# A change to a kernel

A Trainium2 kernel in Tile. Each change is traced through the code before it is run; then its result is given, and at the end why.

## The inputs

From the reference program:

~~~python
D_MODEL = 1024
BATCH = 1
SEQ = 1024
DEPTH = 1
GRID_W = 64
N_HEADS = 8
HEAD_DIM = 64
ATTN_WIDTH = N_HEADS * HEAD_DIM
CONV_WIDTH = D_MODEL // 2
CONV_K = 3
WIN_ROWS_MAX = 8
WIN_COLS = 16
Q_COL_BLOCK = 16
KEY_COL_SPAN = 32
D_FF = 4 * D_MODEL
EPS = 1e-6
NEG_INF = -1e30
PROJ_SPLITS = [ATTN_WIDTH, ATTN_WIDTH, ATTN_WIDTH, CONV_WIDTH, CONV_WIDTH, CONV_WIDTH, D_MODEL]
PROJ_WIDTH = 3 * ATTN_WIDTH + 3 * CONV_WIDTH + 2 * D_MODEL
kernel_name = "hybrid_natten2d_shortconv_gated_encoder"
_drawn_inputs = setup_inputs
def setup_inputs(seed: int = 0) -> dict:
    key = jax.random.key(seed)
    ks = jax.random.split(key, 16)
    f32 = jnp.float32
    def nrm(k, shape, scale):
        return jax.random.normal(k, shape, f32) * scale
    return {
        "x": nrm(ks[0], (BATCH, SEQ, D_MODEL), 1.0),
        "norm1_g": 1.0 + nrm(ks[1], (DEPTH, D_MODEL), 0.02),
        "w_in": nrm(ks[2], (DEPTH, D_MODEL, PROJ_WIDTH), D_MODEL ** -0.5),
        "q_norm_g": 1.0 + nrm(ks[3], (DEPTH, HEAD_DIM), 0.02),
        "k_norm_g": 1.0 + nrm(ks[4], (DEPTH, HEAD_DIM), 0.02),
        "rpb": nrm(ks[5], (DEPTH, N_HEADS, 2 * WIN_ROWS_MAX - 1, 2 * WIN_COLS - 1), 0.5),
        "conv_w": nrm(ks[6], (DEPTH, CONV_K, CONV_WIDTH), CONV_K ** -0.5),
        "w_attn_branch": nrm(ks[7], (DEPTH, ATTN_WIDTH, D_MODEL), ATTN_WIDTH ** -0.5),
        "w_conv_branch": nrm(ks[8], (DEPTH, CONV_WIDTH, D_MODEL), CONV_WIDTH ** -0.5),
        "w_o": nrm(ks[9], (DEPTH, D_MODEL, D_MODEL), D_MODEL ** -0.5),
        "norm2_g": 1.0 + nrm(ks[10], (DEPTH, D_MODEL), 0.02),
        "w_mlp_in": nrm(ks[11], (DEPTH, D_MODEL, D_FF), D_MODEL ** -0.5),
        "w_mlp_out": nrm(ks[12], (DEPTH, D_FF, D_MODEL), D_FF ** -0.5),
    }
def setup_inputs(seed=0):
    import zlib
    import numpy as np
    out = dict(_drawn_inputs(seed))
    spreads = {}
    factors = {'norm1_g': 2.842, 'q_norm_g': 22.906, 'k_norm_g': 28.354, 'norm2_g': 12.19, 'rpb': 34.065}
    for name, (base, spread) in spreads.items():
        noise = np.random.default_rng([zlib.crc32(name.encode()), seed]).standard_normal(out[name].shape)
        drawn = base * np.exp(spread * noise) if base else spread * noise
        out[name] = __import__('jax').numpy.asarray(drawn.astype(out[name].dtype))
    for name, factor in factors.items():
        out[name] = (out[name] * factor).astype(out[name].dtype)
    return out
~~~

## The kernel

This version passes the check below.

~~~python
from contextlib import ExitStack
from itertools import islice
import numpy as np
import concourse.bass as bass
import concourse.tile as tile
from concourse import mybir
from concourse.bass_isa import ReduceOp
from concourse._compat import with_exitstack
F32 = mybir.dt.float32
F16 = mybir.dt.float16
I32 = mybir.dt.int32
AF = mybir.ActivationFunctionType
OP = mybir.AluOpType
AX = mybir.AxisListType.X
D = 1024
S = 1024
H = 8
HD = 64
FF = 4096
EPS = 1e-6
NEG = -1e30
EXP = 0x7F800000
def plan():
    def block(w, groups, per=2, tiles=8, first=0):
        return [(w, first + k, per, groups) for k in range(0, tiles, per)]
    p = [(("V", j), block("w_in", [(1024 + 256 * j, 256)], 4)) for j in range(2)]
    p += [(("Q", 0), block("w_in", [(0, 512)])), (("K", 0), block("w_in", [(512, 512)]))]
    p += [(("C", j), block("w_in", [(c + 128 * j, 128) for c in (2048, 2560, 1536)])) for j in range(4)]
    for j in range(4):
        p.append((("G", j), block("w_in", [(3072 + 256 * j, 256), (4096 + 256 * j, 256)])))
        p += [((k, j), block(w, [(256 * j, 256)], 4, 4)) for k, w in (("A", "w_a"), ("B", "w_b"))]
    p += [(("O", j), block("w_o", [(512 * j, 512)])) for j in range(2)]
    for j in range(9):
        if j < 8:
            p.append((("1", j), block("w_1", [(512 * j, 512)])))
        if j > 0:
            p.append((("2", j - 1), block("w_2", [(0, 1024)], 1, 4, 4 * (j - 1))))
    return p
@with_exitstack
def encoder_block(ctx: ExitStack, tc: tile.TileContext, x, weights, g1, gq, gk, rel, masks, conv_w, g2, out):
    nc = tc.nc
    V, A, G, T, SP = nc.vector, nc.scalar, nc.gpsimd, nc.tensor, nc.sync
    base = ctx.enter_context(tc.tile_pool(name="base", bufs=1))
    rawp = ctx.enter_context(tc.tile_pool(name="rawp", bufs=5))
    wsp = ctx.enter_context(tc.tile_pool(name="wsp", bufs=2))
    psum = ctx.enter_context(tc.tile_pool(name="psum", bufs=2, space=bass.MemoryType.PSUM))
    ctx.enter_context(tc.manual_schedule())
    def bank(tag):
        return psum.tile([128, 512], F32, name="ps_" + tag, tag=tag)
    def bank16(tag):
        return psum.tile([128, 1024], F16, name="ps16_" + tag, tag=tag)
    ring, rc = ["d", "s", "o", "t"], [0]
    def anybank():
        rc[0] += 1
        return bank(ring[rc[0] % 4])
    sc = base.tile([128, 512], F32, name="sc")
    sci = sc.bitcast(I32)
    area = {"keep": [0, 0, 128], "prep": [128, 128, 224], "tmp": [224, 224, 512]}
    def cols_of(kind, n):
        a = area[kind]
        if a[1] + n > a[2]:
            assert kind != "keep"
            a[1] = a[0]
        a[1] += n
        return slice(a[1] - n, a[1])
    def keep(n=1):
        return cols_of("keep", n)
    def tmp(n=1):
        return cols_of("tmp", n)
    def at(c, i, n=1):
        return slice(c.start + i, c.start + i + n)
    def mul(a, b, out=None):
        out = out or tmp(a.stop - a.start)
        V.tensor_tensor(sc[:, out], sc[:, a], sc[:, b], op=OP.mult)
        return out
    def pow2(mx, top, s, inv, floor=True):
        if floor:
            V.tensor_scalar(sc[:, mx], sc[:, mx], 1e-30, None, op0=OP.max)
            yield
        V.tensor_scalar(sci[:, inv], sci[:, mx], EXP, None, op0=OP.bitwise_and)
        yield
        V.tensor_scalar(sci[:, s], sci[:, inv], -1.0, float((254 + top) << 23), op0=OP.mult, op1=OP.add)
        V.tensor_scalar(sci[:, inv], sci[:, inv], 1.0, float(-top * (1 << 23)), op0=OP.mult, op1=OP.add)
        yield
    fg, bg = [], []
    def advance(g):
        try:
            next(g)
            return True
        except StopIteration:
            return False
    def step(n=1):
        for _ in range(n):
            for g in list(fg):
                if not advance(g):
                    fg.remove(g)
    def tick(n=1):
        for _ in range(n):
            while bg and not advance(bg[0]):
                bg.pop(0)
    def drain():
        while fg:
            step()
    def flush():
        while bg:
            tick()
            step()
    late = []
    def unit(mms, post=None, steps=0, ticks=0):
        for ps, l, r, a, b in mms:
            T.matmul(ps, l, r, start=a, stop=b)
        settle()
        if post:
            late.append(post)
        for i in range(max(steps, ticks)):
            if i < steps:
                step()
            if i < ticks:
                tick()
    def settle():
        while late:
            late.pop(0)()
    wpool = {"ws": wsp}
    loads, loaded, done, vhome = [], [0], [0], []
    def load_upto(n):
        while loaded[0] < min(n, len(loads)):
            ch, p, o = loads[loaded[0]]
            loaded[0] += 1
            t = rawp.tile([128, 1024], F32, name="raw")
            m = ch.widths[p][0] * ch.widths[p][1]
            SP.dma_start(t[:, :m], bass.AP(tensor=weights.tensor, offset=weights.offset + o, ap=[[m, 128], [1, m]]))
            ch.raw.append(t)
    class Chunk:
        def __init__(self, widths, tag="ws", rows=None, half=None):
            self.tag, self.rows, self.widths = tag, rows, widths
            self.raw, self.ready, self.half = [], rows is None, half
        def prep(self):
            n = len(self.widths)
            nk = sum(k for k, _ in self.widths)
            rm, a, b, s = (cols_of("prep", i) for i in (nk, 1, 1, 1))
            self.inv = keep()
            o = 0
            for p, (k, w) in enumerate(self.widths):
                V.tensor_reduce(sc[:, at(rm, o, k)], self.raw[p][:, :k * w].rearrange("p (k w) -> p k w", k=k),
                                axis=AX, op=OP.max, apply_absolute_value=True)
                o += k
                yield
            if self.rows is not None:
                while not self.ready:
                    yield
                mul(rm, self.rows, rm)
                yield
            V.tensor_reduce(sc[:, a], sc[:, rm], axis=AX, op=OP.max)
            G.partition_all_reduce(sc[:, b], sc[:, a], 128, ReduceOp.max)
            yield
            yield from pow2(b, 14, s, self.inv)
            if self.rows is not None:
                V.tensor_scalar(sc[:, rm], sc[:, self.rows], sc[:, s], None, op0=OP.mult)
                yield
            tot = sum(k * w for k, w in self.widths)
            if self.half is not None:
                if not self.half:
                    vhome.append(wsp.tile([128, 2, 2, tot], F16, name="w16_v", tag="ws"))
                self.parts = vhome[0][:, self.half]
            else:
                self.parts = wpool[self.tag].tile([128, 2, tot], F16, name="w16_" + self.tag, tag=self.tag)
            f = o = 0
            todo = []
            for p, (k, w) in enumerate(self.widths):
                if self.rows is None:
                    todo.append((p, [(0, k * w, s.start)], f))
                else:
                    todo.append((p, [(i * w, w, rm.start + o + i) for i in range(k)], f))
                f += k * w
                o += k
            prev = None
            for it in todo + [None]:
                if prev:
                    p, parts, f = prev
                    for o, m, c in parts:
                        V.scalar_tensor_tensor(self.parts[:, 1, f + o:f + o + m], self.raw[p][:, o:o + m],
                                               sc[:, c:c + 1], self.parts[:, 0, f + o:f + o + m],
                                               op0=OP.mult, op1=OP.subtract)
                    done[0] += 1
                    load_upto(done[0] + 5)
                if it:
                    p, parts, f = it
                    for o, m, c in parts:
                        A.activation(self.parts[:, 0, f + o:f + o + m], self.raw[p][:, o:o + m], AF.Copy,
                                     scale=sc[:, c:c + 1])
                prev = it
                yield
    def push(*chunks):
        for ch in chunks:
            bg.append(ch.prep())
    rowsA, rowsB, rowsM = keep(4), keep(4), keep(8)
    rowsH = [keep(4) for _ in range(8)]
    rows = {"A": lambda j: rowsA, "B": lambda j: rowsB, "O": lambda j: rowsM, "2": lambda j: rowsH[j]}
    chunks, offset = {}, 0
    for (kind, j), pieces in plan():
        ch = chunks[kind, j] = Chunk([(nk, sum(n for _, n in cs)) for _, _, nk, cs in pieces],
                                     {"A": "wa", "B": "wb"}.get(kind, "ws"),
                                     rows[kind](j) if kind in rows else None, j if kind == "V" else None)
        for p, (k, w) in enumerate(ch.widths):
            loads.append((ch, p, offset))
            offset += 128 * k * w
    cV, cConv, cG, cA, cB, cO, c1, c2 = ([chunks[k, j] for j in range(n)] for k, n in
                                         (("V", 2), ("C", 4), ("G", 4), ("A", 4), ("B", 4), ("O", 2), ("1", 8),
                                          ("2", 8)))
    cQ, cK = chunks["Q", 0], chunks["K", 0]
    pqk, pln = ExitStack(), ExitStack()
    wqk = pqk.enter_context(tc.tile_pool(name="pqk", bufs=2, side="right"))
    w1p = pln.enter_context(tc.tile_pool(name="pln", bufs=2, side="right"))
    xt = {}
    def load_x(b):
        xt[b] = w1p.tile([128, D], F32, name="xt", bufs=3)
        SP.dma_start(xt[b], x[b * 128:(b + 1) * 128, :])
    def bcast(dst, src, n):
        SP.dma_start(dst, bass.AP(tensor=src.tensor, offset=src.offset, ap=[[0, 128], [1, n]]))
    gt = w1p.tile([128, D], F32, name="gt", bufs=1)
    gqk = base.tile([128, 2, HD], F32, name="gqk")
    cw = base.tile([128, 4, 3], F32, name="cw")
    mk = base.tile([128, 2, 384], F32, name="mk")
    load_x(0)
    bcast(gt, g1, D)
    load_upto(2)
    load_x(1)
    load_upto(4)
    load_x(2)
    bcast(gqk[:, 0], gq, HD)
    bcast(gqk[:, 1], gk, HD)
    load_upto(5)
    SP.dma_start(cw, conv_w)
    SP.dma_start(mk, masks)
    idi = w1p.tile([128, 128], I32, name="idi", bufs=1)
    ident = base.tile([128, 128], F16, name="ident")
    G.iota(idi, pattern=[[1, 128]], base=0, channel_multiplier=-1)
    V.tensor_scalar(ident, idi, 0.0, None, op0=OP.is_equal)
    UT = base.tile([128, 2, 8, S], F16, name="uT", tag="U")
    QD = base.tile([128, 4, 2, 2, S], F16, name="qD", tag="Q")
    KD = base.tile([128, 8, S], F16, name="kD", tag="K")
    VT = base.tile([128, 8, 2, 512], F16, name="vT", tag="V")
    def gain(g, top, s, inv):
        m = tmp()
        V.tensor_reduce(sc[:, m], g, axis=AX, op=OP.max, apply_absolute_value=True)
        yield
        V.tensor_scalar(sc[:, m], sc[:, m], 2.0 ** -20, None, op0=OP.max)
        yield
        yield from pow2(m, top, s, inv, floor=False)
    def rstd(ss, n, y):
        k = ss.stop - ss.start
        v, q = tmp(k), tmp(k)
        V.tensor_scalar(sc[:, v], sc[:, ss], 1.0 / n, EPS, op0=OP.mult, op1=OP.add)
        A.activation(sc[:, q], sc[:, v], AF.Sqrt)
        yield
        V.reciprocal(sc[:, y], sc[:, q])
        yield
        V.scalar_tensor_tensor(sc[:, q], sc[:, y], -0.5, sc[:, y], op0=OP.mult, op1=OP.mult)
        yield
        mul(q, v, q)
        yield
        V.scalar_tensor_tensor(sc[:, y], sc[:, q], 1.5, sc[:, y], op0=OP.add, op1=OP.mult)
        yield
    def ln_vec(pool, xin, g, s, res, eng):
        us = pool.tile([128, D], F32, name="us")
        ss, y = tmp(), tmp()
        A.activation(us, xin, AF.Square, accum_out=sc[:, ss])
        yield
        yield from rstd(ss, D, y)
        mul(y, s, y)
        yield
        V.scalar_tensor_tensor(us, xin, sc[:, y], g, op0=OP.mult, op1=OP.mult)
        u16 = pool.tile([128, 2, D], F16, name="u16")
        A.activation(u16[:, 0], us, AF.Copy)
        yield
        eng.tensor_tensor(u16[:, 1], us, u16[:, 0], op=OP.subtract)
        res.append(u16)
    def ln_trans(u16, b, dst):
        for s in range(2):
            pt = bank16("t")
            for k in range(8):
                T.transpose(pt[:, k * 128:(k + 1) * 128], u16[:, s, k * 128:(k + 1) * 128], ident)
            o = dst[:, s, :, b * 128:(b + 1) * 128]
            i = pt.rearrange("p (k t) -> p k t", k=8)
            if s == 0:
                A.activation(o, i, AF.Copy)
            else:
                V.tensor_copy(o, i)
    PASSES = ((0, 0), (0, 1), (1, 0))
    def group(ps, pairs):
        return [(ps, l, r, i == 0, i == len(pairs) - 1) for i, (l, r) in enumerate(pairs)]
    def tok_mms(ps, act, b, ch, nk, w, c, n=512):
        return group(ps, [(act(sa, k)[:, b * 128:(b + 1) * 128], ch.parts[:, sw, k * w + c:k * w + c + n])
                          for k in range(nk) for sa, sw in PASSES])
    def ch_mms(ps, act, half, ch, nk, w, c):
        return group(ps, [(ch.parts[:, sw, k * w + c:k * w + c + 128], act(sa, k)[:, half * 512:half * 512 + 512])
                          for k in range(nk) for sw, sa in PASSES])
    actU = lambda s, k: UT[:, s, k]
    su, isu = keep(), keep()
    sgq, isgq, sgk, isgk = (keep() for _ in range(4))
    u16 = [[] for _ in range(8)]
    fg.append(gain(gt, 9, su, isu))
    fg.append(ln_vec(w1p, xt[0], gt, su, u16[0], G))
    step(5)
    push(cV[0])
    while fg:
        step(1)
        tick(1)
    fg.append(ln_vec(w1p, xt[1], gt, su, u16[1], G))
    ln_trans(u16[0][0], 0, UT)
    while bg:
        tick()
        step()
    drain()
    load_x(3)
    push(cV[1])
    fg.append(gain(gqk[:, 0], 11, sgq, isgq))
    fg.append(gain(gqk[:, 1], 11, sgk, isgk))
    def v_unit(b, j, steps, ticks):
        ps = bank("ds"[j])
        def post():
            hi, lo = (VT[:, b, s, 256 * j:256 * j + 256] for s in range(2))
            A.activation(hi, ps[:, :256], AF.Copy, scale=2.0 ** -20)
            V.scalar_tensor_tensor(lo, ps[:, :256], 2.0 ** -20, hi, op0=OP.mult, op1=OP.subtract)
        unit(tok_mms(ps[:, :256], actU, b, cV[j], 8, 256, 0, 256), post, steps, ticks)
    for b in range(8):
        if b + 2 < 8:
            fg.append(ln_vec(w1p, xt[b + 2], gt, su, u16[b + 2], G))
        v_unit(b, 0, 5, 4)
        if b == 1:
            flush()
            push(cQ)
            v_unit(0, 1, 2, 1)
        if b + 1 < 8:
            while not u16[b + 1]:
                step()
            ln_trans(u16[b + 1][0], b + 1, UT)
        if b >= 1:
            v_unit(b, 1, 5, 2)
        if b + 4 < 8:
            load_x(b + 4)
    drain()
    flush()
    pln.close()
    base2 = ctx.enter_context(tc.tile_pool(name="base2", bufs=1))
    BT = base2.tile([128, 2, 4, S], F16, name="bT", tag="B")
    pbias = ExitStack()
    wbias = pbias.enter_context(tc.tile_pool(name="pbias", bufs=2))
    cneg, cinv = keep(), keep()
    mul(isgq, isgk, cneg)
    mul(sgq, sgk, cinv)
    V.tensor_scalar(sc[:, cneg], sc[:, cneg], -0.125, None, op0=OP.mult)
    V.tensor_scalar(sc[:, cinv], sc[:, cinv], 8.0, None, op0=OP.mult)
    def bias_load(p):
        t = wbias.tile([128, 2, 3, 128], F32, name="bias")
        for r in range(16):
            o = (15 - r) * 8
            SP.dma_start(t[8 * r:8 * r + 8], rel[:, 2 * p:2 * p + 2, :, o:o + 128])
        m = wbias.tile([128, 2, 384], F32, name="biasm")
        return t, m
    def bias_make(t, m, e):
        te = t[:, e].rearrange("p b k -> p (b k)")
        V.scalar_tensor_tensor(te, te, sc[:, cinv], mk[:, 0], op0=OP.mult, op1=OP.add)
        G.tensor_tensor(m[:, e], te, mk[:, 1], op=OP.add)
    bias = {0: bias_load(0)}
    def qk_vec(ps, inv, g, sg, kind, res):
        qs = wqk.tile([128, 512], F32, name="qs", bufs=2)
        sq = wqk.tile([128, 512], F32, name="sq", bufs=1)
        A.activation(qs, ps, AF.Copy, scale=sc[:, inv])
        A.activation(sq, qs, AF.Square)
        yield
        ss, y = tmp(8), tmp(8)
        V.tensor_reduce(sc[:, ss], sq.rearrange("p (h d) -> p h d", h=8), axis=AX, op=OP.add)
        yield
        yield from rstd(ss, HD, y)
        V.tensor_scalar(sc[:, y], sc[:, y], sc[:, sg], None, op0=OP.mult)
        yield
        q3 = qs.rearrange("p (h d) -> p h d", h=8)
        V.tensor_tensor(q3, q3, sc[:, y][:, :, None].to_broadcast([128, 8, HD]), op=OP.mult)
        yield
        V.tensor_tensor(q3, q3, g[:, None, :].to_broadcast([128, 8, HD]), op=OP.mult)
        if kind == "q":
            t = wqk.tile([128, 2, 8, HD], F16, name="q16")
            hi, lo = t[:, 0], t[:, 1]
        else:
            t = wqk.tile([128, 8, 2, HD], F16, name="k16")
            hi, lo = t[:, :, 0], t[:, :, 1]
        A.activation(hi, q3, AF.Copy)
        yield
        V.tensor_tensor(lo, q3, hi, op=OP.subtract)
        res.append(t)
    def q_trans(t, b):
        pt = bank16("t")
        p4 = pt.rearrange("p (a s t) -> p a s t", a=4, s=2)
        for a in range(4):
            for s in range(2):
                T.transpose(p4[:, a, s], t[:, s, 2 * a:2 * a + 2].rearrange("p h d -> p (h d)"), ident)
        tok = slice(b * 128, (b + 1) * 128)
        def post():
            A.activation(QD[0:64, :, 0, :, tok], p4[0:64], AF.Copy)
            V.tensor_copy(QD[64:128, :, 1, :, tok], p4[64:128])
        late.append(post)
    def k_trans(t, b):
        pt = bank16("t")
        for h in range(8):
            T.transpose(pt[:, h * 128:(h + 1) * 128], t[:, h].rearrange("p s d -> p (s d)"), ident)
        late.append(lambda: A.activation(KD[:, :, b * 128:(b + 1) * 128],
                                         pt.rearrange("p (h t) -> p h t", h=8), AF.Copy))
    def dup():
        for a in range(4):
            SP.dma_start(QD[64:128, a, 0], QD[0:64, a, 0])
            SP.dma_start(QD[0:64, a, 1], QD[64:128, a, 1])
    q16 = {}
    todo = [("q", b) for b in range(8)] + [("k", b) for b in range(8)]
    def finish_qk(n):
        kind, b = todo[n]
        while not q16[n]:
            step()
        (q_trans if kind == "q" else k_trans)(q16.pop(n)[0], b)
    iqk = {}
    for n, (kind, b) in enumerate(todo):
        ch = cQ if kind == "q" else cK
        if b == 0:
            iqk[kind] = mul(isu, ch.inv, keep())
            push(cK if kind == "q" else cConv[0])
        ps = bank("do"[n % 2])
        q16[n] = []
        def post(ps=ps, kind=kind, n=n):
            fg.append(qk_vec(ps, iqk[kind], gqk[:, 0 if kind == "q" else 1], sgq if kind == "q" else sgk,
                             kind, q16[n]))
        unit(tok_mms(ps, actU, b, ch, 8, 512, 0), post, 6, 3)
        if n >= 3:
            finish_qk(n - 3)
        if n == 11:
            dup()
        if n in (5, 6):
            bias_make(*bias[0], n - 5)
        if b == 7:
            flush()
    settle()
    conv_ready = {}
    def conv_start(j):
        ch = cConv[j]
        ch.iv = mul(isu, ch.inv, keep())
        ch.cwj = cols_of("prep", 3)
        V.tensor_scalar(sc[:, ch.cwj], cw[:, j], sc[:, ch.iv], None, op0=OP.mult)
    conv_start(0)
    first = [bank("o"), bank("o")]
    for half in range(2):
        unit(ch_mms(first[half], actU, half, cConv[0], 8, 384, 0), None, 8, 0)
        finish_qk(13 + half)
    while not q16[15]:
        step()
    settle()
    finish_qk(15)
    settle()
    drain()
    pqk.close()
    p2 = ExitStack()
    w2p = p2.enter_context(tc.tile_pool(name="p2", bufs=2))
    def perm(t, half=None):
        v = t.rearrange("p (r b c) -> p b r c", r=16, b=8)
        return v if half is None else v[:, 4 * half:4 * half + 4]
    def conv_post(j, g, half, ps, d):
        ch = cConv[j]
        p3 = ps.rearrange("p (b r c) -> p b r c", b=4, r=16)
        if g == 0:
            if half == 0:
                d["z"] = w2p.tile([128, S + 2], F32, name="z", bufs=1)
                G.memset(d["z"][:, 0:1], 0.0)
                G.memset(d["z"][:, S + 1:S + 2], 0.0)
            A.activation(perm(d["z"][:, 1:S + 1], half), p3, AF.Copy, scale=sc[:, ch.iv])
            return
        if g == 1:
            zn = perm(d["z"][:, 1:S + 1], half)
            V.tensor_tensor(zn, p3, zn, op=OP.mult)
            if half == 1:
                d["cv"] = w2p.tile([128, S], F32, name="cv", bufs=1)
                conv_tail.append(conv_taps(ch, d))
            return
        while not d.get("taps"):
            yield
        cv = d["cv"]
        V.tensor_tensor(perm(cv, half), p3, perm(cv, half), op=OP.mult)
        if half == 1:
            conv_tail.append(conv_split(j, cv))
    def conv_taps(ch, d):
        z, cv, c = d["z"], d["cv"], ch.cwj
        A.activation(cv, z[:, 0:S], AF.Copy, scale=sc[:, at(c, 0)])
        yield
        for k in (1, 2):
            for o in (0, 512):
                t = w2p.tile([128, 512], F32, name="tap", bufs=1)
                G.tensor_scalar(t, z[:, k + o:k + o + 512], sc[:, at(c, k)], 1.0, op0=OP.mult, op1=OP.mult)
                G.tensor_tensor(cv[:, o:o + 512], cv[:, o:o + 512], t, op=OP.add)
                yield
        d["taps"] = True
    def conv_split(j, cv):
        ch = cConv[j]
        m, s, inv = tmp(), tmp(), tmp()
        V.tensor_reduce(sc[:, m], cv, axis=AX, op=OP.max, apply_absolute_value=True)
        yield
        yield from pow2(m, 14, s, inv)
        mul(inv, ch.iv, at(rowsB, j))
        G.tensor_scalar(cv, cv, sc[:, s], 1.0, op0=OP.mult, op1=OP.mult)
        yield
        bh, bl = (BT[:, w, j].rearrange("p (b r c) -> p b r c", b=8, r=16) for w in range(2))
        A.activation(bh, perm(cv), AF.Copy)
        yield
        G.tensor_tensor(bl, perm(cv), bh, op=OP.subtract)
    def conv_mms(first):
        for j in range(4):
            if j:
                flush()
                conv_start(j)
            push(cConv[j + 1] if j < 3 else cG[0])
            d = {}
            for g in range(3):
                for half in range(2):
                    if j == 0 and g == 0:
                        ps = first[half]
                    else:
                        ps = bank("d")
                        yield from ch_mms(ps, actU, half, cConv[j], 8, 384, 128 * g)
                    conv_q.append(conv_post(j, g, half, ps, d))
    conv_q, conv_live, conv_tail = [], [], []
    def conv_step(n):
        conv_live.extend(conv_q)
        conv_q.clear()
        while conv_live and not advance(conv_live[0]):
            conv_live.pop(0)
        for _ in range(n):
            if conv_tail and not advance(conv_tail[0]):
                conv_tail.pop(0)
    steps = [(p, i, e) for p in range(4) for i in range(8) for e in range(2)]
    N = len(steps)
    st, obank = {}, {}
    def rng(i):
        lo, hi = max(i - 1, 0), min(i + 1, 7)
        return lo, hi - lo + 1
    def at_qk(s):
        p, i, e = steps[s]
        lo, nb = rng(i)
        ps = bank("s")
        for w in range(2):
            T.matmul(ps[:, :nb * 128], QD[:, p, e, w, i * 128:(i + 1) * 128],
                     KD[:, 2 * p + e, lo * 128:(lo + nb) * 128], start=w == 0, stop=w == 1)
        st[s] = {"ps": ps, "n": nb * 128}
    def at_max(s):
        p, i, e = steps[s]
        d = st[s]
        t, m = bias[p]
        if 0 < i < 7:
            bm = m[:, e]
        else:
            bm = (t[:, e, 1:3] if i == 0 else t[:, e, 0:2]).rearrange("p b k -> p (b k)")
        z = d["z"] = w2p.tile([128, 384], F32, name="sz", bufs=3)
        d["mx"] = tmp()
        V.tensor_tensor_reduce(z[:, :d["n"]], d["ps"][:, :d["n"]], bm, sc[:, cneg], 3.0e38, OP.add, OP.min,
                               accum_out=sc[:, d["mx"]])
    def at_exp(s):
        d = st[s]
        d["sm"] = tmp()
        z = d["z"][:, :d["n"]]
        A.activation(z, z, AF.Exp, scale=-1.0, bias=sc[:, d["mx"]], accum_out=sc[:, d["sm"]])
    def at_recip(s):
        d = st[s]
        d["r"] = tmp()
        V.reciprocal(sc[:, d["r"]], sc[:, d["sm"]])
    def at_hi(s):
        d = st[s]
        n = d["n"]
        V.tensor_scalar(sc[:, d["r"]], sc[:, d["r"]], 2.0 ** 14, None, op0=OP.mult)
        d["P"] = w2p.tile([128, 2, 384], F16, name="P16", bufs=3)
        A.activation(d["P"][:, 0, :n], d["z"][:, :n], AF.Copy, scale=sc[:, d["r"]])
    def at_lo(s):
        d = st[s]
        n, P = d["n"], d["P"]
        V.scalar_tensor_tensor(P[:, 1, :n], d["z"][:, :n], sc[:, d["r"]], P[:, 0, :n],
                               op0=OP.mult, op1=OP.subtract)
    def at_trans(s):
        d = st[s]
        nb = d["n"] // 128
        pt = d["pt"] = bank16("t")
        for w in range(2):
            for k in range(nb):
                o = (w * nb + k) * 128
                T.transpose(pt[:, o:o + 128], d["P"][:, w, k * 128:(k + 1) * 128], ident)
    def at_evac(s):
        d = st[s]
        nb = d["n"] // 128
        PT = d["PT"] = w2p.tile([128, 2, 3, 128], F16, name="PT", bufs=4)
        A.activation(PT[:, :, :nb].rearrange("p s k t -> p s (k t)"),
                     d["pt"][:, :2 * nb * 128].rearrange("p (s k) -> p s k", s=2), AF.Copy)
    def at_pv(s):
        p, i, _ = steps[s]
        lo, nb = rng(i)
        if i % 4 == 0:
            obank[p] = bank("o")
        O = obank[p]
        seq = [(k, sp, sv) for k in range(nb) for sp, sv in PASSES]
        for n, (k, sp, sv) in enumerate(seq):
            for e in range(2):
                hd = (2 * p + e) * HD
                T.matmul(O[64 * e:64 * e + 64, (i % 4) * 128:(i % 4 + 1) * 128],
                         VT[:, lo + k, sv, hd:hd + HD], st[s + e]["PT"][:, sp, k],
                         start=n == 0, stop=n == len(seq) - 1)
        for e in range(2):
            del st[s + e]
    def at_out(s):
        p, i, _ = steps[s]
        if i % 4 == 3:
            O = obank[p]
            half = slice((i // 4) * 512, (i // 4 + 1) * 512)
            hi, lo_ = QD[:, p, 0, 0, half], QD[:, p, 0, 1, half]
            A.activation(hi, O, AF.Copy, scale=2.0 ** -14)
            V.scalar_tensor_tensor(lo_, O, 2.0 ** -14, hi, op0=OP.mult, op1=OP.subtract)
    conv = conv_mms(first)
    def emit(n):
        for ps, l, r, a, b in islice(conv, n):
            T.matmul(ps, l, r, start=a, stop=b)
    for k in range(N + 9):
        p, w = k // 16, k % 16
        if p < 3 and w == 3:
            bias[p + 1] = bias_load(p + 1)
        if p < 3 and w in (9, 11):
            bias_make(*bias[p + 1], (w - 9) // 2)
        ok = lambda d: 0 <= k - d < N
        if ok(0):
            at_qk(k)
        emit(4)
        if ok(2):
            at_recip(k - 2)
        if ok(3):
            at_lo(k - 3)
        if ok(5):
            at_evac(k - 5)
        if ok(2):
            at_hi(k - 2)
        if ok(1):
            at_max(k - 1)
        conv_step(2)
        tick(1)
        if ok(1):
            at_exp(k - 1)
        tick(1)
        if ok(4):
            at_trans(k - 4)
        emit(3 if k % 2 else 4)
        if k % 2 == 1 and ok(7):
            at_pv(k - 7)
        if k % 2 == 0 and ok(8):
            at_out(k - 8)
    emit(1000)
    while conv_live or conv_tail or conv_q:
        conv_step(1)
    flush()
    for k in range(4):
        V.tensor_scalar(sc[:, at(rowsA, k)], sc[:, cV[k // 2].inv], sc[:, isu], 2.0 ** 20, op0=OP.mult, op1=OP.mult)
    for ch in cA + cB:
        ch.ready = True
    p2.close()
    pbias.close()
    p3 = ExitStack()
    wpool["wa"] = wpool["wb"] = p3.enter_context(tc.tile_pool(name="wab", bufs=2))
    w3p = p3.enter_context(tc.tile_pool(name="p3", bufs=2))
    M = (base.tile([128, 8, S], F16, name="mH", tag="K"), base.tile([128, 8, S], F16, name="mL", tag="V"))
    push(cA[0], cB[0])
    actA = lambda s, k: QD[:, k, 0, s]
    actB = lambda s, k: BT[:, s, k]
    invG = {}
    def m_split(n, m, s):
        A.activation(M[0][:, n], m, AF.Copy, scale=sc[:, s])
        yield
        V.scalar_tensor_tensor(M[1][:, n], m, sc[:, s], M[0][:, n], op0=OP.mult, op1=OP.subtract)
    def m_done(n, m):
        mx, s = tmp(), tmp()
        V.tensor_reduce(sc[:, mx], m, axis=AX, op=OP.max, apply_absolute_value=True)
        yield
        yield from pow2(mx, 14, s, at(rowsM, n))
        yield from m_split(n, m, s)
    def gate_units(n, sg, post):
        j, cc = n // 2, (n % 2) * 128
        for g in range(2):
            for half in range(2):
                ps = anybank()
                def fin(ps=ps, g=g, half=half):
                    t = sg[g, half] = w3p.tile([128, 512], F32, name=f"sg{g}")
                    A.activation(t, ps, AF.Sigmoid, scale=sc[:, invG[j]])
                    post(g, half, t)
                unit(ch_mms(ps, actU, half, cG[j], 8, 512, 256 * g + cc), fin, 3, 3)
    def branch_units(n, post):
        j, cc = n // 2, (n % 2) * 128
        for g, act, ch in ((0, actA, cA[j]), (1, actB, cB[j])):
            for half in range(2):
                ps = anybank()
                unit(ch_mms(ps, act, half, ch, 4, 256, cc),
                     lambda ps=ps, g=g, half=half, ch=ch: post(g, half, ps, sc[:, ch.inv]), 2, 1)
    for n in range(8):
        j = n // 2
        if n % 2 == 0:
            if n:
                flush()
            invG[j] = mul(isu, cG[j].inv, keep())
        if n % 2 == 0 and 0 < n < 6 or n == 1:
            push(cG[j + 1], cA[j + 1], cB[j + 1])
        sg, y, mt = {}, {}, []
        def add(half, t, sg=sg, mt=mt):
            if not mt:
                mt.append(w3p.tile([128, S], F32, name="m", bufs=1))
            m = mt[0]
            V.tensor_tensor(m[:, half * 512:half * 512 + 512], sg[0, half], t, op=OP.add)
        if n < 7:
            gate_units(n, sg, lambda g, half, t: None)
            if n == 0:
                flush()
            def post(g, half, ps, iv, sg=sg, add=add):
                t = sg[g, half]
                V.scalar_tensor_tensor(t, ps, iv, t, op0=OP.mult, op1=OP.mult)
                if g == 1:
                    add(half, t)
            branch_units(n, post)
            late.append(lambda n=n, mt=mt: fg.append(m_done(n, mt[0])))
        else:
            flush()
            push(cO[0])
            tick(4)
            def post(g, half, ps, iv, y=y):
                y[g, half] = w3p.tile([128, 512], F32, name=f"y{g}")
                A.activation(y[g, half], ps, AF.Copy, scale=iv)
            branch_units(n, post)
            X1 = base.tile([128, 8, D], F32, name="x1", tag="Q")
            for b in range(8):
                SP.dma_start(X1[:, b], x[b * 128:(b + 1) * 128, :])
            settle()
            drain()
            s7 = tmp()
            def bound():
                mm, m2, mx = tmp(4), tmp(2), tmp()
                for g in range(2):
                    for half in range(2):
                        V.tensor_reduce(sc[:, at(mm, 2 * half + g)], y[g, half], axis=AX, op=OP.max,
                                        apply_absolute_value=True)
                yield
                V.tensor_tensor(sc[:, m2], sc[:, mm.start:mm.start + 4:2], sc[:, mm.start + 1:mm.start + 4:2],
                                op=OP.add)
                V.tensor_reduce(sc[:, mx], sc[:, m2], axis=AX, op=OP.max)
                yield from pow2(mx, 14, s7, at(rowsM, 7))
                for ch in cO:
                    ch.ready = True
            fg.append(bound())
            def post7(g, half, t, add=add):
                V.tensor_tensor(t, t, y[g, half], op=OP.mult)
                if g == 1:
                    add(half, t)
            gate_units(n, sg, post7)
            settle()
            fg.append(m_split(n, mt[0], s7))
    drain()
    flush()
    p3.close()
    p4 = ExitStack()
    w4p = p4.enter_context(tc.tile_pool(name="p4", bufs=2))
    g2t = w4p.tile([128, D], F32, name="g2t", bufs=1)
    bcast(g2t, g2, D)
    su2, isu2 = keep(), keep()
    fg.append(gain(g2t, 9, su2, isu2))
    U2 = base.tile([128, 2, 8, S], F16, name="u2T", tag="U")
    actM = lambda s, k: M[s][:, k]
    actU2 = lambda s, k: U2[:, s, k]
    push(cO[1])
    v16 = [[] for _ in range(8)]
    def proj(b, half, post=None):
        ps = anybank()
        def fin():
            o = X1[:, b, 512 * half:512 * half + 512]
            V.scalar_tensor_tensor(o, ps, sc[:, cO[half].inv], o, op0=OP.mult, op1=OP.add)
            if half:
                fg.append(ln_vec(w4p, X1[:, b], g2t, su2, v16[b], V))
        unit(tok_mms(ps, actM, b, cO[half], 8, 512, 0), fin, 6, 3)
    def trans2(b):
        while not v16[b]:
            step()
        ln_trans(v16[b][0], b, U2)
    for b in range(8):
        proj(b, 0)
    flush()
    push(c1[0])
    for b in range(8):
        proj(b, 1)
        if b >= 3:
            trans2(b - 3)
    flush()
    settle()
    Ht = {}
    def h_done(c, n, hh, r, mx, cc):
        s, inv, s2 = tmp(), tmp(), tmp()
        V.tensor_tensor(sc[:, at(mx, 0)], sc[:, at(mx, 0)], sc[:, at(mx, 1)], op=OP.max)
        yield
        yield from pow2(at(mx, 0), 6, s, inv)
        A.activation(hh[:, 0, n], r, AF.Square, scale=sc[:, s])
        mul(s, s, s2)
        mul(cc, inv, inv)
        yield
        mul(inv, inv, at(rowsH[c], n))
        V.scalar_tensor_tensor(r, r, sc[:, s2], r, op0=OP.mult, op1=OP.mult)
        yield
        V.tensor_tensor(hh[:, 1, n], r, hh[:, 0, n], op=OP.subtract)
    def mlp_in(c):
        ch = c1[c]
        cc = mul(isu2, ch.inv, keep())
        hh = (base if c % 3 < 2 else base2).tile([128, 2, 4, S], F16, name="hT", tag=("K", "V", "B")[c % 3])
        Ht[c] = hh
        for q in range(2):
            ns = (2 * q, 2 * q + 1)
            r = {}
            mx = {n: tmp(2) for n in ns}
            for half in range(2):
                for n in ns:
                    ps = anybank()
                    def post(n=n, half=half, ps=ps, r=r, mx=mx):
                        if not half:
                            r[n] = w4p.tile([128, S], F32, name="r", bufs=4)
                        V.tensor_scalar(r[n][:, half * 512:half * 512 + 512], ps, 0.0, None, op0=OP.max, op1=OP.max,
                                        accum_out=sc[:, at(mx[n], half)])
                        if half:
                            fg.append(h_done(c, n, hh, r[n], mx[n], cc))
                    unit(ch_mms(ps, actU2, half, ch, 8, 512, 128 * n), post, 5, 3)
                    if c == 0 and q == 0 and half == 0:
                        trans2(5 + n)
                        if n == 1:
                            trans2(7)
    def mlp_out(c, last=False):
        ch = c2[c]
        hh = Ht.pop(c)
        actH = lambda s, k: hh[:, s, k]
        for b in range(8):
            for half in range(2):
                ps = anybank()
                def post(b=b, half=half, ps=ps):
                    o = X1[:, b, half * 512:half * 512 + 512]
                    V.scalar_tensor_tensor(o, ps, sc[:, ch.inv], o, op0=OP.mult, op1=OP.add)
                    if last:
                        SP.dma_start(out[b * 128:(b + 1) * 128, half * 512:half * 512 + 512], o)
                unit(tok_mms(ps, actH, b, ch, 4, 1024, 512 * half), post, 2, 2)
    def finished(c):
        settle()
        drain()
        c2[c].ready = True
    push(c1[1])
    mlp_in(0)
    flush()
    for c in range(1, 8):
        finished(c - 1)
        push(c2[c - 1])
        mlp_in(c)
        flush()
        if c == 7:
            finished(7)
        push(c1[c + 1] if c < 7 else c2[7])
        mlp_out(c - 1)
        flush()
    mlp_out(7, True)
    settle()
    p4.close()
def _masks():
    r = np.arange(16)[:, None, None, None, None]
    c = np.arange(8)[None, :, None, None, None]
    bb = np.arange(3)[None, None, :, None, None]
    kr = np.arange(16)[None, None, None, :, None]
    kc = np.arange(8)[None, None, None, None, :]
    start = np.clip(r - 4, 0, 8)
    row = (kr >= start) & (kr < start + 8)
    rel = 8 * bb + kc - c
    colm = (rel >= 0) & (rel <= 15)
    full = (16, 8, 3, 16, 8)
    row, colm = (np.broadcast_to(a, full).reshape(128, 384) for a in (row, colm))
    return np.stack([np.where(a, 0.0, NEG) for a in (row, colm)], 1).astype(np.float32)
def kernel(x, norm1_g, w_in, q_norm_g, k_norm_g, rpb, conv_w, w_attn_branch, w_conv_branch, w_o,
           norm2_g, w_mlp_in, w_mlp_out):
    import concourse.bacc as bacc
    from concourse.bass_utils import run_bass_kernel_spmd
    a = {k: np.asarray(v) for k, v in dict(
        x=x, g1=norm1_g, w_in=w_in, gq=q_norm_g, gk=k_norm_g, conv_w=conv_w, w_a=w_attn_branch,
        w_b=w_conv_branch, w_o=w_o, g2=norm2_g, w_1=w_mlp_in, w_2=w_mlp_out).items()}
    x0 = a["x"][0]
    arrays = {"x": x0.reshape(16, 8, 8, D).transpose(1, 0, 2, 3).reshape(S, D)}
    arrays["weights"] = np.concatenate([
        np.concatenate([a[w][0][128 * k0:128 * (k0 + nk), c:c + n].reshape(nk, 128, n) for c, n in cs], 2)
        .transpose(1, 0, 2).reshape(-1) for _, pieces in plan() for w, k0, nk, cs in pieces])
    for k in ("g1", "gq", "gk", "g2"):
        arrays[k] = a[k][0]
    pad = np.zeros((H, 31, 31), np.float32)
    pad[:, 8:23] = np.asarray(rpb)[0]
    rel = np.empty((8, H, 3, 31, 8), np.float32)
    for c in range(8):
        for bb in range(3):
            o = 8 * bb - c + 7
            rel[c, :, bb] = pad[:, :, o:o + 8]
    arrays["rel"] = rel.reshape(8, H, 3, 248)
    arrays["masks"] = _masks()
    arrays["conv_w"] = a["conv_w"][0].reshape(3, 4, 128).transpose(2, 1, 0)
    arrays = {"in_" + k: np.ascontiguousarray(v) for k, v in arrays.items()}
    nc = bacc.Bacc("TRN2", target_bir_lowering=False, num_devices=1)
    args = {k[3:]: nc.dram_tensor(k, v.shape, mybir.dt.from_np(v.dtype), kind="ExternalInput").ap()
            for k, v in arrays.items()}
    args["out"] = nc.dram_tensor("out_y", (S, D), F32, kind="ExternalOutput").ap()
    with tile.TileContext(nc) as tc:
        encoder_block(tc, **args)
    r = run_bass_kernel_spmd(nc, [arrays], core_ids=[0])
    y = r.results[0]["out_y"].reshape(8, 16, 8, D).transpose(1, 0, 2, 3)
    return np.ascontiguousarray(y).reshape(1, S, D)
~~~

## The check

Each version is built for the chip and then run in the instruction-level simulator with its race detector on. The run must end, and the outputs must be finite and agree with the reference within bounds. A version can fail by a data race, a semaphore race, a deadlock, NaN or inf, wrong values, a read of memory that it has not written, or a refusal by the build. The simulator fills memory that was never written with NaN and refuses most reads of bytes that still belong to an earlier tile. Tile gives a tile its slot at its first write; tiles of one tag take their slots in the order in which the code first writes them, while other ready work may be reordered; a deadlock over slots is found when the kernel is built.

## Change 1, to the kernel above

~~~diff
--- before.py
+++ after.py
@@ -221,8 +221,14 @@
     gqk = base.tile([128, 2, HD], F32, name="gqk")
     cw = base.tile([128, 4, 3], F32, name="cw")
     mk = base.tile([128, 2, 384], F32, name="mk")
+    warm = tmp()
+    V.memset(sc[:, warm], 1.0)
+    A.activation(sc[:, warm], sc[:, warm], AF.Sqrt)
+    grow = w1p.tile([1, D], F32, name="grow", tag="us")
+    gcol = w1p.tile([128, 8], F32, name="gcol", bufs=1)
     load_x(0)
-    bcast(gt, g1, D)
+    SP.dma_start(grow, bass.AP(tensor=g1.tensor, offset=g1.offset, ap=[[D, 1], [1, D]]))
+    SP.dma_start(gcol, bass.AP(tensor=g1.tensor, offset=g1.offset, ap=[[8, 128], [1, 8]]))
     load_upto(2)
     load_x(1)
     load_upto(4)
@@ -236,13 +242,17 @@
     ident = base.tile([128, 128], F16, name="ident")
     G.iota(idi, pattern=[[1, 128]], base=0, channel_multiplier=-1)
     V.tensor_scalar(ident, idi, 0.0, None, op0=OP.is_equal)
+    G.partition_broadcast(gt, grow, 128)
     UT = base.tile([128, 2, 8, S], F16, name="uT", tag="U")
     QD = base.tile([128, 4, 2, 2, S], F16, name="qD", tag="Q")
     KD = base.tile([128, 8, S], F16, name="kD", tag="K")
     VT = base.tile([128, 8, 2, 512], F16, name="vT", tag="V")
-    def gain(g, top, s, inv):
+    def gain(g, top, s, inv, across=False):
         m = tmp()
         V.tensor_reduce(sc[:, m], g, axis=AX, op=OP.max, apply_absolute_value=True)
+        if across:
+            m, a = tmp(), m
+            G.partition_all_reduce(sc[:, m], sc[:, a], 128, ReduceOp.max)
         yield
         V.tensor_scalar(sc[:, m], sc[:, m], 2.0 ** -20, None, op0=OP.max)
         yield
@@ -261,7 +271,7 @@
         yield
         V.scalar_tensor_tensor(sc[:, y], sc[:, q], 1.5, sc[:, y], op0=OP.add, op1=OP.mult)
         yield
-    def ln_vec(pool, xin, g, s, res, eng):
+    def ln_vec(pool, xin, g, s, res, eng, bufs=3):
         us = pool.tile([128, D], F32, name="us")
         ss, y = tmp(), tmp()
         A.activation(us, xin, AF.Square, accum_out=sc[:, ss])
@@ -270,7 +280,7 @@
         mul(y, s, y)
         yield
         V.scalar_tensor_tensor(us, xin, sc[:, y], g, op0=OP.mult, op1=OP.mult)
-        u16 = pool.tile([128, 2, D], F16, name="u16")
+        u16 = pool.tile([128, 2, D], F16, name="u16", bufs=bufs)
         A.activation(u16[:, 0], us, AF.Copy)
         yield
         eng.tensor_tensor(u16[:, 1], us, u16[:, 0], op=OP.subtract)
@@ -299,19 +309,20 @@
     su, isu = keep(), keep()
     sgq, isgq, sgk, isgk = (keep() for _ in range(4))
     u16 = [[] for _ in range(8)]
-    fg.append(gain(gt, 9, su, isu))
-    fg.append(ln_vec(w1p, xt[0], gt, su, u16[0], G))
-    step(5)
+    def start_ln(b):
+        fg.append(ln_vec(w1p, xt[b], gt, su, u16[b], G))
+    start_ln(0)
+    fg.append(gain(gcol, 9, su, isu, True))
+    step(2)
     push(cV[0])
-    while fg:
-        step(1)
-        tick(1)
-    fg.append(ln_vec(w1p, xt[1], gt, su, u16[1], G))
+    tick()
+    while not u16[0]:
+        step()
+    start_ln(1)
     ln_trans(u16[0][0], 0, UT)
     while bg:
         tick()
         step()
-    drain()
     load_x(3)
     push(cV[1])
     fg.append(gain(gqk[:, 0], 11, sgq, isgq))
@@ -324,8 +335,11 @@
             V.scalar_tensor_tensor(lo, ps[:, :256], 2.0 ** -20, hi, op0=OP.mult, op1=OP.subtract)
         unit(tok_mms(ps[:, :256], actU, b, cV[j], 8, 256, 0, 256), post, steps, ticks)
     for b in range(8):
-        if b + 2 < 8:
-            fg.append(ln_vec(w1p, xt[b + 2], gt, su, u16[b + 2], G))
+        for n in ([2, 3] if b == 0 else [b + 3]):
+            if n < 8:
+                start_ln(n)
+                if n + 1 < 8 and n > 2:
+                    load_x(n + 1)
         v_unit(b, 0, 5, 4)
         if b == 1:
             flush()
@@ -337,8 +351,6 @@
             ln_trans(u16[b + 1][0], b + 1, UT)
         if b >= 1:
             v_unit(b, 1, 5, 2)
-        if b + 4 < 8:
-            load_x(b + 4)
     drain()
     flush()
     pln.close()
@@ -776,7 +788,7 @@
             o = X1[:, b, 512 * half:512 * half + 512]
             V.scalar_tensor_tensor(o, ps, sc[:, cO[half].inv], o, op0=OP.mult, op1=OP.add)
             if half:
-                fg.append(ln_vec(w4p, X1[:, b], g2t, su2, v16[b], V))
+                fg.append(ln_vec(w4p, X1[:, b], g2t, su2, v16[b], V, 2))
         unit(tok_mms(ps, actM, b, cO[half], 8, 512, 0), fin, 6, 3)
     def trans2(b):
         while not v16[b]:
~~~

### Trace

Step 1. Hunks in order.
- Hunk 1: new column `warm` in `sc`, with a memset and an in-place Sqrt. New `grow` `[1, D]` in `w1p` under tag `"us"` (2 slots) and `gcol` `[128, 8]`. Two DMAs replace the broadcast of `g1`.
- Hunk 2: `G.partition_broadcast(gt, grow, 128)`. `gain` gets `across`.
- Hunks 3, 4: `ln_vec` gets `bufs=3`, used for tag `u16` only.
- Hunk 5: `start_ln`. `ln_vec` 0 starts ahead of `gain`, and the `drain()` goes.
- Hunk 6: the V loop starts `ln_vec` 2 and 3 at b=0, then b+3. `load_x(n + 1)` moves up with it.
- Hunk 7: the old `load_x(b + 4)` at the end of a trip is removed.
- Hunk 8: the second norm passes 2 for `u16`.

Step 2. `warm`. `tmp` and `sc` exist by this line. The memset writes one fp32 column, then ScalarE reads and writes the same column of an SBUF tile. The operands are legal, and Tile tracks the dependency on `sc`. The column returns to the ring at 224..511 and holds nothing needed later.

Step 3. Are `grow` and `gcol` filled properly? `grow` names row 0 with 1024 contiguous elements. `gcol[p, i]` is g1[8p+i], which covers 128*8 = 1024 elements once. Both are written by DMA before their readers. `gt` is now written by GpSimd from SBUF partition 0 into SBUF, with no PSUM operand. Its first reader is the `scalar_tensor_tensor` in `ln_vec`, traced after the broadcast.

Step 4. `gain(..., True)`: `m, a = tmp(), m` evaluates the right side first, so `a` is the reduced column and `m` the fresh one. The all-reduce reads `a` and writes `m`. Later lines use `m`, the maximum of absolute values over all 1024 gains, the number that each partition computed before. The power of two is unchanged.

Step 5. Is `su` written before use, with `ln_vec` first in `fg`? Calls of `ln_vec`:
- 1: square
- 2: v and Sqrt
- 3: reciprocal
- 4: first `scalar_tensor_tensor`
- 5: mul
- 6: last rstd operation
- 7: `mul(y, s, y)`
- 8: `us` times gain, and the copy to `u16`
- 9: subtraction and append

`gain` does the reduce in call 1, the floor in 2, the mask in 3, and `su`/`isu` in 4. `su` arrives at step 4 and is read at step 7, so that order holds.

Step 6. The removed `drain()`. One tick precedes the loop. `cV[0]` has 2 pieces, so its prep calls are: two reduces, the all-reduce, three for `pow2`, then three for the split, and the tenth ends it. The loop `while bg` therefore runs calls 2 to 10, nine trips with nine steps. `ln_vec` 1 needs exactly nine calls, so it is finished and `u16[1]` is filled. `load_x(3)` takes the slot of `xt[0]`, whose last reader was traced earlier. No fault here.

Step 7. Tag `us` up to this point, 2 slots: grow takes slot 0, us0 slot 1, us1 slot 0 after grow's broadcast, all with their predecessors' readers already traced. Growth in space is one 4 KiB `u16` slot plus a little, less than would call for a sum; the total with the right-side pool was not formed.

Step 8. Trip b=0. `start_ln(2)`, then `start_ln(3)` and `load_x(4)`. xt[4] takes the slot of xt[1], whose readers (calls 1 and 8 of `ln_vec` 1) are all traced. `v_unit(0, 0, 5, 4)` runs max(5, 4) = 5 steps. Both generators reach call 5. us2 took slot 1 and us3 slot 0. `while not u16[1]` is already satisfied, so no more steps are taken, and b=0 skips `v_unit(b, 1, ...)`. `ln_vec` 2 still owes calls 6, 7, 8 and 9.

Step 9. Trip b=1. `start_ln(4)` then `load_x(5)`. Which slot does xt[5] want? With `bufs=3` it is that of xt[2]. But `V.scalar_tensor_tensor(us, xin, ...)` of `ln_vec` 2, call 8, still has to read xt[2] and is written after this DMA. The DMA on SP must wait for a V instruction that comes later in the code. By itself that need not close a cycle: the raw pieces of `cV[1]` were loaded by the initial `load_upto(4)`, so V can still get on.

Step 10. The same trip, tag `us`. `v_unit(1, 0, 5, 4)`, first step: `ln_vec` 2 call 6, `ln_vec` 3 call 6, `ln_vec` 4 call 1. That call 1 is `A.activation(us, xin, AF.Square, ...)`, the first write of us4. Both slots are held by us2 and us3, and us4's turn is us2's slot. us2 is released only after call 8 (`A.activation(u16[:, 0], us, AF.Copy)`) and call 9 (GpSimd subtraction). Call 8 comes two steps later on the same ScalarE stream. ScalarE's queue is strict FIFO in the Trainium skill (TensorE page), so if the written order is the issue order, the Square waits for a release that needs a Copy behind it. V closes the ring too: `ln_vec` 4's call 2 on V reads the `ss` of that Square, and is written before call 8 of `ln_vec` 2.

Step 11. Could the reordering of ready work undo this? A free scheduler could put the Copy and call 8 ahead of the blocked Square, since they do not depend on us4. The kernel, however, opens `tc.manual_schedule()`, whose body is not printed. If it holds each engine to its written order, the cycle is fixed at build.

Step 12. Remaining places. `u16` with 3 slots: u16_3 needs `ln_trans` 0, already traced, and u16_4 needs `ln_trans` 1, traced at b=0, so no cycle comes from this tag. Later trips append `ln_vec` b+3 with two behind it. In the second norm, six steps per unit let `ln_vec` b end before b+2 starts, so two `us` slots suffice there.

Step 13. Weighing. Arithmetic, gain scale and first-write order hold. The one fault is three `us` tiles live over two slots at b=1, with xt[5] likewise asked for ahead of xt[2]'s last read. Under written order this is a slot deadlock found when the kernel is built. The doubt is how far the scheduler may reorder. The forecast is a deadlock.

Verdict before the run: it deadlocks (chance of passing: 27 in 100).

### Result

The version deadlocked.

~~~text
DeadlockException: Deadlock detected!
Tile xt_262 (needed by I-263, InstDMACopy from kernel.py::217) is waiting for a slot of tag 'xt' (without tag= or offset=, a tile's tag is its name) of pool 'pln' (bufs=3); all of that tag's slots are held by xt_184, xt_186, xt_98.
Tile us_293 (needed by I-294, InstActivation from kernel.py::277) is waiting for a slot of tag 'us' (without tag= or offset=, a tile's tag is its name) of pool 'pln' (bufs=2); all of that tag's slots are held by us_215, us_217.
If the tiles on a line above must be live at the same time, raise bufs= for their tag or give some of them another tag.
  line 920, in kernel: with tile.TileContext(nc) as tc:
~~~

## Trying a fix

Step 10 found it: us_293 is us4, whose two slots us_215 and us_217 (us2, us3) hold; xt_262 is step 9's xt[5], waiting on xt[2]. A repair must write the last uses of `ln_vec` 2 before `start_ln(4)`; a third `us` slot would cost 4 KiB.

~~~diff
--- before.py
+++ after.py
@@ -338,4 +338,6 @@
         for n in ([2, 3] if b == 0 else [b + 3]):
             if n < 8:
+                while not u16[n - 2]:
+                    step()
                 start_ln(n)
                 if n + 1 < 8 and n > 2:
~~~

At b=1 four extra steps finish `ln_vec` 2 and 3, so us4 and xt[5] want slots whose last readers are already written. For n=2 and 3 the loop is empty; from n=5 on the list is already filled. In `u16`, u16_4 follows `ln_trans` 1. No space is added. The new gain broadcast remains unproved by a run, as does anything the deadlock hid; the order argument outweighs that. Chance of passing: 88 in 100.

The patched version passed the check.

The run confirms the order of steps; the patched version was not run on a chip. The patch cures the fault, keeping every hunk of the change. It gives up the interleaving of block 4's first calls with the tails of blocks 2 and 3. "must write" is too strong: by the trace, `us` with `bufs=3` in `w1p` may be another place to mend, but no run tested it or its space.

## Why change 1 failed

When all slots of its tag are held, a tile's first write has to wait until an earlier tile of its tag gives up a slot; when that release is written later behind the waiting instruction, and written order is kept, nothing frees the slot. The original kernel was protected: it started block b+2 after `u16[b]` was filled and loaded b+4 after `u16[b + 1]`.

On a chip. The build stops while the instructions are being ordered, so no program exists and nothing reaches a chip.

The trace in hindsight. Step 10 decided it, and its count holds: call 2 of block 4 comes before call 8 of block 2. Step 9 holds too. Step 12 is wrong that later trips have "two behind it": by its steps at b=1, block 4 would reach its ninth call before b=2, so b=1 is the one bad trip. Step 11 rested on the unprinted `tc.manual_schedule()`; the result settles that reordering did not free the slots. Step 7 left the space total unformed, and the patched version's pass settles that the added `u16` slot fits.

To carry over. When a change starts software-pipelined generators or loads earlier under a manual schedule, count for each tag the tiles still awaiting a last use in written order at every new first write, and compare with `bufs`. Where no slot is free, see whether the release needs an instruction that itself waits behind the new first write: only then is it a deadlock, and by step 9 the load of `xt[5]` alone need not have been one. Raising one tag (`u16` to 3) does not cover its companion `us`, left at 2.
